# Expert phase: deferring the scaling of the first row half's output into the next job, with new buffers and shifted semaphore counts

A Trainium2 kernel in raw Bass, reviewed for correctness before it was run.

## The reference

~~~python
import math
import jax, jax.numpy as jnp
from jax import lax
import numpy as np
D_MODEL = 1024
BATCH = 1
SEQ = 1024
DEPTH = 1
N_META = 16
BLK = 128
WINDOW = 128
ROPE_THETA = 10000.0
EPS = 1e-6
NEG_INF = -1e30
SWA_HQ = 8
SWA_HKV = 2
SWA_G = SWA_HQ // SWA_HKV
SWA_DH = 64
DIFF_H = 8
DIFF_DQ = 32
DIFF_DV = 2 * DIFF_DQ
IN_WIDTHS = (SWA_HQ * SWA_DH, SWA_HKV * SWA_DH, SWA_HKV * SWA_DH,
             DIFF_H * 2 * DIFF_DQ, DIFF_H * 2 * DIFF_DQ, DIFF_H * DIFF_DV)
IN_WIDTH = 2304
MIX_WIDTH = SWA_HQ * SWA_DH + DIFF_H * DIFF_DV
N_EXPERTS = 32
TOP_K = 4
D_FF = D_MODEL
SWIGLU_LIMIT = 7.0
SWIGLU_ALPHA = 1.702
MOE_BLK = 128
kernel_name = "hymba_swa_sink_diffattn_gptoss_moe"
def _rmsnorm(x, g, eps=EPS):
    xf = x.astype(jnp.float32)
    y = xf * lax.rsqrt(jnp.mean(xf * xf, axis=-1, keepdims=True) + eps)
    return (y * g.astype(jnp.float32)).astype(x.dtype)
def _rope(x, pos):
    d = x.shape[-1]
    inv = ROPE_THETA ** (-jnp.arange(0, d, 2, dtype=jnp.float32) / d)
    ang = pos.astype(jnp.float32)[:, None] * inv[None, :]
    cos = jnp.cos(ang)[None, :, None, :]
    sin = jnp.sin(ang)[None, :, None, :]
    xf = x.astype(jnp.float32)
    x1, x2 = xf[..., : d // 2], xf[..., d // 2:]
    out = jnp.concatenate([x1 * cos - x2 * sin, x2 * cos + x1 * sin], axis=-1)
    return out.astype(x.dtype)
def _band(t):
    pad = [(0, 0)] * t.ndim
    pad[1] = (1, 1)
    tp = jnp.pad(t, pad)
    return jnp.concatenate([tp[:, :-2], tp[:, 1:-1], tp[:, 2:]], axis=2)
def _swa_sink_attention(q, k, v, sink, pos):
    B, L = q.shape[0], q.shape[1]
    P = BLK - N_META
    nb = (L + P) // BLK
    front = ((0, 0), (P, 0), (0, 0), (0, 0))
    qb = jnp.pad(q, front).reshape(B, nb, BLK, SWA_HKV, SWA_G, SWA_DH)
    kb = jnp.pad(k, front).reshape(B, nb, BLK, SWA_HKV, SWA_DH)
    vb = jnp.pad(v, front).reshape(B, nb, BLK, SWA_HKV, SWA_DH)
    k_band, v_band = _band(kb), _band(vb)
    k_meta, v_meta = k[:, :N_META], v[:, :N_META]
    pb = jnp.concatenate([jnp.full((P,), -1, jnp.int32), pos]).reshape(nb, BLK)
    pbp = jnp.pad(pb, ((1, 1), (0, 0)), constant_values=-1)
    p_band = jnp.concatenate([pbp[:-2], pbp[1:-1], pbp[2:]], axis=1)
    band_ok = (p_band[:, None, :] >= N_META) & (jnp.abs(pb[:, :, None] - p_band[:, None, :]) <= WINDOW)
    scale = SWA_DH ** -0.5
    s_meta = jnp.einsum('bnqhgd,bkhd->bnhgqk', qb, k_meta, preferred_element_type=jnp.float32) * scale
    s_band = jnp.einsum('bnqhgd,bnkhd->bnhgqk', qb, k_band, preferred_element_type=jnp.float32) * scale
    s_band = jnp.where(band_ok[None, :, None, None], s_band, NEG_INF)
    s_sink = jnp.broadcast_to(sink.astype(jnp.float32).reshape(1, 1, SWA_HKV, SWA_G, 1, 1),
                              s_meta.shape[:-1] + (1,))
    probs = jax.nn.softmax(jnp.concatenate([s_meta, s_band, s_sink], axis=-1), axis=-1).astype(v.dtype)
    o = (jnp.einsum('bnhgqk,bkhd->bnqhgd', probs[..., :N_META], v_meta)
         + jnp.einsum('bnhgqk,bnkhd->bnqhgd', probs[..., N_META:N_META + 3 * BLK], v_band))
    return o.reshape(B, nb * BLK, SWA_HQ * SWA_DH)[:, P:]
def _diff_attention(q1, q2, k1, k2, v, lam):
    B, L = q1.shape[0], q1.shape[1]
    nq = -(-L // BLK)
    pad_q = ((0, 0), (0, nq * BLK - L), (0, 0), (0, 0))
    def to_blocks(t):
        return jnp.moveaxis(jnp.pad(t, pad_q).reshape(B, nq, BLK, DIFF_H, DIFF_DQ), 1, 0)
    scale = DIFF_DQ ** -0.5
    def one_block(qs):
        a, b = qs
        p1 = jax.nn.softmax(jnp.einsum('bqhd,bkhd->bhqk', a, k1, preferred_element_type=jnp.float32) * scale, axis=-1)
        p2 = jax.nn.softmax(jnp.einsum('bqhd,bkhd->bhqk', b, k2, preferred_element_type=jnp.float32) * scale, axis=-1)
        return jnp.einsum('bhqk,bkhd->bqhd', (p1 - lam * p2).astype(v.dtype), v)
    o = lax.map(one_block, (to_blocks(q1), to_blocks(q2)))
    return jnp.moveaxis(o, 0, 1).reshape(B, nq * BLK, DIFF_H, DIFF_DV)[:, :L]
def _clamped_swiglu(a):
    glu, lin = a[..., :D_FF], a[..., D_FF:]
    glu = jnp.minimum(glu, SWIGLU_LIMIT)
    lin = jnp.clip(lin, -SWIGLU_LIMIT, SWIGLU_LIMIT)
    return glu * jax.nn.sigmoid(SWIGLU_ALPHA * glu) * (lin + 1.0)
def _moe(h, w_router, b_router, w_mlp1, b_mlp1, w_mlp2, b_mlp2):
    T, D = h.shape
    logits = (h @ w_router + b_router).astype(jnp.float32)
    top_val, top_idx = lax.top_k(logits, TOP_K)
    gates = jax.nn.softmax(top_val, axis=-1)
    A = T * TOP_K
    flat_e = top_idx.reshape(A)
    flat_tok = jnp.arange(A, dtype=jnp.int32) // TOP_K
    flat_gate = gates.reshape(A)
    order = jnp.argsort(flat_e)
    e_sorted = flat_e[order]
    counts = jnp.bincount(flat_e, length=N_EXPERTS).astype(jnp.int32)
    padded = (counts + MOE_BLK - 1) // MOE_BLK * MOE_BLK
    pad_end = jnp.cumsum(padded)
    pad_start = pad_end - padded
    start = jnp.cumsum(counts) - counts
    dest = pad_start[e_sorted] + (jnp.arange(A, dtype=jnp.int32) - start[e_sorted])
    n_blocks = -(-A // MOE_BLK) + N_EXPERTS
    n_slots = n_blocks * MOE_BLK
    slot_tok = jnp.full((n_slots,), T, jnp.int32).at[dest].set(flat_tok[order])
    slot_gate = jnp.zeros((n_slots,), jnp.float32).at[dest].set(flat_gate[order])
    block_start = jnp.arange(n_blocks, dtype=jnp.int32) * MOE_BLK
    block_expert = jnp.minimum(jnp.searchsorted(pad_end, block_start, side='right'), N_EXPERTS - 1)
    h_ext = jnp.concatenate([h, jnp.zeros((1, D), h.dtype)], axis=0)
    xs = h_ext[slot_tok].reshape(n_blocks, MOE_BLK, D)
    def expert_block(args):
        xb, e = args
        a = xb @ w_mlp1[e] + b_mlp1[e]
        return _clamped_swiglu(a) @ w_mlp2[e] + b_mlp2[e]
    ys = lax.map(expert_block, (xs, block_expert)).reshape(n_slots, D)
    ys = ys * slot_gate[:, None].astype(ys.dtype)
    return jax.ops.segment_sum(ys, slot_tok, num_segments=T + 1)[:T]
def setup_inputs(seed: int = 0) -> dict:
    key = jax.random.key(seed)
    ks = jax.random.split(key, 24)
    f32 = jnp.float32
    def nrm(k, shape, s):
        return jax.random.normal(k, shape, f32) * s
    def gain(k, shape):
        return 1.0 + 0.05 * jax.random.normal(k, shape, f32)
    return {
        "x": nrm(ks[0], (BATCH, SEQ, D_MODEL), 1.0),
        "meta_tokens": nrm(ks[1], (N_META, D_MODEL), 1.0),
        "g_attn": gain(ks[2], (DEPTH, D_MODEL)),
        "w_in": nrm(ks[3], (DEPTH, D_MODEL, IN_WIDTH), D_MODEL ** -0.5),
        "g_q_swa": gain(ks[4], (DEPTH, SWA_DH)),
        "g_k_swa": gain(ks[5], (DEPTH, SWA_DH)),
        "g_q_diff": gain(ks[6], (DEPTH, DIFF_DQ)),
        "g_k_diff": gain(ks[7], (DEPTH, DIFF_DQ)),
        "sink_swa": nrm(ks[8], (DEPTH, SWA_HQ), 0.5),
        "lambda_q1": nrm(ks[9], (DEPTH, DIFF_DQ), 0.1),
        "lambda_k1": nrm(ks[10], (DEPTH, DIFF_DQ), 0.1),
        "lambda_q2": nrm(ks[11], (DEPTH, DIFF_DQ), 0.1),
        "lambda_k2": nrm(ks[12], (DEPTH, DIFF_DQ), 0.1),
        "g_diff_head": gain(ks[13], (DEPTH, DIFF_DV)),
        "w_out": nrm(ks[14], (DEPTH, MIX_WIDTH, D_MODEL), MIX_WIDTH ** -0.5),
        "g_ffn": gain(ks[15], (DEPTH, D_MODEL)),
        "w_router": nrm(ks[16], (DEPTH, D_MODEL, N_EXPERTS), D_MODEL ** -0.5),
        "b_router": nrm(ks[17], (DEPTH, N_EXPERTS), 0.01),
        "w_mlp1": nrm(ks[18], (DEPTH, N_EXPERTS, D_MODEL, 2 * D_FF), D_MODEL ** -0.5),
        "b_mlp1": nrm(ks[19], (DEPTH, N_EXPERTS, 2 * D_FF), 0.02),
        "w_mlp2": nrm(ks[20], (DEPTH, N_EXPERTS, D_FF, D_MODEL), D_FF ** -0.5),
        "b_mlp2": nrm(ks[21], (DEPTH, N_EXPERTS, D_MODEL), 0.02),
    }
def reference(x, meta_tokens, g_attn, w_in, g_q_swa, g_k_swa, g_q_diff, g_k_diff, sink_swa,
              lambda_q1, lambda_k1, lambda_q2, lambda_k2, g_diff_head, w_out, g_ffn,
              w_router, b_router, w_mlp1, b_mlp1, w_mlp2, b_mlp2):
    B = x.shape[0]
    meta = jnp.broadcast_to(meta_tokens.astype(x.dtype)[None], (B, N_META, D_MODEL))
    h = jnp.concatenate([meta, x], axis=1)
    L = h.shape[1]
    pos = jnp.arange(L, dtype=jnp.int32)
    offs = [0]
    for w in IN_WIDTHS:
        offs.append(offs[-1] + w)
    for l in range(DEPTH):
        lambda_init = 0.8 - 0.6 * math.exp(-0.3 * l)
        u = _rmsnorm(h, g_attn[l])
        proj = u @ w_in[l]
        qa, ka, va, qd, kd, vd = [proj[..., offs[i]:offs[i + 1]] for i in range(6)]
        qa = _rope(_rmsnorm(qa.reshape(B, L, SWA_HQ, SWA_DH), g_q_swa[l]), pos)
        ka = _rope(_rmsnorm(ka.reshape(B, L, SWA_HKV, SWA_DH), g_k_swa[l]), pos)
        va = va.reshape(B, L, SWA_HKV, SWA_DH)
        out_a = _swa_sink_attention(qa, ka, va, sink_swa[l], pos)
        qd = qd.reshape(B, L, DIFF_H, 2, DIFF_DQ)
        kd = kd.reshape(B, L, DIFF_H, 2, DIFF_DQ)
        q1 = _rope(_rmsnorm(qd[..., 0, :], g_q_diff[l]), pos)
        q2 = _rope(_rmsnorm(qd[..., 1, :], g_q_diff[l]), pos)
        k1 = _rope(_rmsnorm(kd[..., 0, :], g_k_diff[l]), pos)
        k2 = _rope(_rmsnorm(kd[..., 1, :], g_k_diff[l]), pos)
        vd = vd.reshape(B, L, DIFF_H, DIFF_DV)
        lam = (jnp.exp(jnp.sum(lambda_q1[l].astype(jnp.float32) * lambda_k1[l].astype(jnp.float32)))
               - jnp.exp(jnp.sum(lambda_q2[l].astype(jnp.float32) * lambda_k2[l].astype(jnp.float32)))
               + lambda_init)
        od = _diff_attention(q1, q2, k1, k2, vd, lam)
        out_b = (_rmsnorm(od, g_diff_head[l], 1e-5) * (1.0 - lambda_init)).reshape(B, L, DIFF_H * DIFF_DV)
        mixed = jnp.concatenate([out_a, out_b], axis=-1)
        h = h + mixed @ w_out[l]
        v = _rmsnorm(h, g_ffn[l]).reshape(B * L, D_MODEL)
        y = _moe(v, w_router[l], b_router[l], w_mlp1[l], b_mlp1[l], w_mlp2[l], b_mlp2[l])
        h = h + y.reshape(B, L, D_MODEL)
    return h[:, N_META:]
_drawn_inputs = setup_inputs
def setup_inputs(seed=0):
    import zlib
    import numpy as np
    out = dict(_drawn_inputs(seed))
    spreads = {}
    factors = {'g_q_swa': 5.522,
     'g_k_swa': 3.717,
     'sink_swa': 8.0,
     'lambda_q2': 3.492,
     'b_mlp1': 5.73,
     'b_mlp2': 6.584}
    for name, (base, spread) in spreads.items():
        noise = np.random.default_rng([zlib.crc32(name.encode()), seed]).standard_normal(out[name].shape)
        drawn = base * np.exp(spread * noise) if base else spread * noise
        out[name] = __import__('jax').numpy.asarray(drawn.astype(out[name].dtype))
    for name, factor in factors.items():
        out[name] = (out[name] * factor).astype(out[name].dtype)
    return out
~~~

## The kernel before

This version passed the check below.

Parts that the change does not touch are left out, as marked.

~~~python
import math
from contextlib import ExitStack
import numpy as np
import concourse.bass as bass
from concourse import mybir
F32 = mybir.dt.float32
F32R = mybir.dt.float32r
I32 = mybir.dt.int32
U32 = mybir.dt.uint32
ALU = mybir.AluOpType
ACT = mybir.ActivationFunctionType
AX = mybir.AxisListType
P = 128
D = 1024
KC = D // P
SEQ = 1024
NT = SEQ // P
N_META = 16
KEYS = SEQ + N_META
EPS = 1e-6
EPS_HEAD = 1e-5
HQ, HKV, DH = 8, 2, 64
G = HQ // HKV
HD, DQ, DV = 8, 32, 64
LAMBDA_INIT = 0.8 - 0.6 * math.exp(0.0)
QA, KA, VA, QD, KD, VD, IN_W = 0, 512, 640, 768, 1280, 1792, 2304
R_KA, R_QD, R_KD, R_W = 512, 640, 1152, 1664
RC = R_W // P
N_EXP, TOP_K = 32, 4
LIMIT, ALPHA = 7.0, 1.702
GLU_LIMIT = LIMIT / (1.0 + math.exp(-ALPHA * LIMIT))
CAP = SEQ
JOB = 2 * P
FEW = P // 2
MAX_JOBS = N_EXP + SEQ * TOP_K // JOB - 1
NJ = 64
NEG = -1e30
# ... lines 38 to 47 left out
def project(nc, a, v_all, ident, early_win, qk_dram):
    with ExitStack() as ctx:
        sb = lambda n, s, d=F32: ctx.enter_context(nc.sbuf_tensor(n, s, d))
        used = []
        def sem(n):
            used.append(nc.alloc_semaphore(n + "_in"))
            return used[-1]
        T = NT + 1
        RAW, RING, GW = 4, 13, 512
        LENT = early_win.SLOTS
        LATE = 2 * KC - RING
        groups = [(VD, VD + 512, None, 0, 0), (QD, QD + 512, R_QD, DQ, 0), (KD, KD + 512, R_KD, DQ, 1),
                  (QA, QA + 512, 0, DH, 0), (KA, KA + 256, R_KA, DH, 1)]
        NG = len(groups)
# ... lines 62 to 64 left out
        NI = len(items)
        first_of = [min(i for i in range(NI) if items[i][0] == g) for g in range(NG)]
        last_of = [max(i for i in range(NI) if items[i][0] == g) for g in range(NG)]
        FH = first_of[1]
        early_win.stores = [32 * ((NI - FH + 1 - i) // 2) for i in range(2)]
        NP = NG * KC
# ... lines 71 to 94 left out
        ptu = ctx.enter_context(nc.psum_tensor("ptu", [P, 2, 512], F32))
        ptq = ctx.enter_context(nc.psum_tensor("ptq", [P, 2, 512], F32))
        pp = ctx.enter_context(nc.psum_tensor("pp", [P, 4, 512], F32))
# ... lines 98 to 285 left out
        def _(dve):
# ... lines 287 to 326 left out
            def rotate(i):
# ... lines 328 to 340 left out
                dve.tensor_tensor(o[:, :, 0, :], x[:, :, 0, :], y[:, :, 1, :], ALU.subtract).then_inc(ro_done, 1)
                dve.tensor_tensor(o[:, :, 1, :], x[:, :, 1, :], y[:, :, 0, :], ALU.add).then_inc(ro_done, 1)
            def low_qk(i):
                h = i - FH
# ... lines 345 to 408 left out
        def _(pe):
# ... lines 410 to 426 left out
            def products(i, k0, k1):
# ... lines 428 to 430 left out
                for k in range(k0, k1):
# ... lines 432 to 437 left out
                    if i == last_of[g] and k < LATE:
                        ins.then_inc(w_used, 1)
                if k1 == KC:
                    ins.then_inc(proj_ps, 1)
# ... lines 442 to 462 left out
C_ID, C_TRI, C_EXP, C_BASE, C_JOB, C_STEP, C_W = 0, 128, 256, 288, 320, 384, 388
class FirstWindow:
    TILES, SLOTS = 2, 4
    NK = (TILES + 1) * P
    LOADS = 2 + 8
    def __init__(self, nc, ctx):
        sb = lambda n, s, d=F32: ctx.enter_context(nc.sbuf_tensor(n, s, d))
        sem = lambda n: ctx.enter_context(nc.semaphore(n))
# ... lines 471 to 497 left out
class FirstPieces:
    SLOTS = 4
    def __init__(self, nc, ctx):
        self.raw = ctx.enter_context(nc.sbuf_tensor("raw_first", [P, self.SLOTS, 2048], F32, side="right"))
        self.landed = [ctx.enter_context(nc.semaphore(f"w_landed{i}")) for i in range(self.SLOTS)]
# ... lines 503 to 510 left out
class FirstRows:
    def __init__(self, nc, ctx):
        sb = lambda n, s, d=F32: ctx.enter_context(nc.sbuf_tensor(n, s, d))
        sem = lambda n: ctx.enter_context(nc.semaphore(n))
# ... lines 515 to 520 left out
class RouteWeights:
    LOADS = 8
    def __init__(self, nc, ctx, first):
        sb = lambda n, s, d=F32: ctx.enter_context(nc.sbuf_tensor(n, s, d, side="right"))
# ... lines 525 to 533 left out
        self.landed = ctx.enter_context(nc.semaphore("route_landed"))
# ... lines 535 to 546 left out
class HeadNorm:
    AHEAD = 2
    def __init__(self, nc, ctx, mixed, weights):
        sb = lambda n, s, d=F32: ctx.enter_context(nc.sbuf_tensor(n, s, d, side="right"))
        sem = lambda n: ctx.enter_context(nc.semaphore(n))
# ... lines 552 to 566 left out
    def heads(self, dve, step, t):
# ... lines 568 to 570 left out
        if t >= 1:
            dve.wait_ge(self.head_done, t)
        dve.tensor_reduce(self.hs[:, :], self.hsq[:, :].rearrange("p (h d) -> p h d", d=DV), AX.X, ALU.add).then_inc(self.hs_done, 1)
        dve.wait_ge(self.hstd_done, t + 1)
        step(dve.reciprocal(self.hr[:, :], self.hr[:, :]))
        step(dve.tensor_tensor(v, v, self.hr[:, :].unsqueeze(2).broadcast_to((P, HD, DV)), ALU.mult))
        dve.tensor_tensor(v, v, self.gd[:, :].unsqueeze(1).broadcast_to((P, HD, DV)), ALU.mult).then_inc(self.head_done, 1)
class DiffStacks:
    def __init__(self, nc, ctx, ident, early_win):
        sb = lambda n, s, d=F32: ctx.enter_context(nc.sbuf_tensor(n, s, d))
        sem = lambda n: ctx.enter_context(nc.semaphore(n))
# ... lines 582 to 596 left out
def attend_diff(nc, a, v_all, mixed, qk_dram, early_win, stacks, weights, norm):
    with ExitStack() as ctx:
        sb = lambda n, s, d=F32: ctx.enter_context(nc.sbuf_tensor(n, s, d))
        sem = lambda n: ctx.enter_context(nc.semaphore(n))
        ps = lambda n, s: ctx.enter_context(nc.psum_tensor(n, s, F32))
# ... lines 602 to 619 left out
        S = lambda i: s_ps[i][:, :, :].rearrange("p b n -> p (b n)")
# ... lines 621 to 628 left out
        U = HD * NT
        NG = U // 4
        LAG = 7
        STEPS = U + LAG + 2
# ... lines 633 to 650 left out
        def _(act):
# ... lines 652 to 665 left out
            def copy_meta(g):
                act.wait_ge(m_ready, 4 * g + 4)
                if g >= 2:
                    act.wait_ge(o_ready, g - 1)
                act.copy(pt[0:N_META, g % 2, 8, :], o_ps[0:N_META, :]).then_inc(m_copied, 1)
            def copy_second(u):
                act.wait_ge(t_ready, 2 * u + 2)
# ... lines 673 to 676 left out
            for n in range(STEPS):
# ... lines 678 to 680 left out
                if g is not None:
                    act.wait_ge(o_ready, g + 1)
                    if g >= 1:
                        act.wait_ge(x_ready, use_of[("back", g - 1)] + 1)
                    act.copy(ot[:, :], o_ps[DV:P, :]).then_inc(ot_done, 1)
                if 2 <= n <= U + 1:
                    copy_first(n - 2)
# ... lines 688 to 698 left out
        def _(dve):
            step = chained(dve, dve_chain)
            dve.wait_ge(const_landed, 16 * 4)
            for i in range(2):
                dve.tensor_tensor_reduce(lam[:, 2 * i, :], lam[:, 2 * i, :], lam[:, 2 * i + 1, :], 1.0, 0.0,
                                         ALU.mult, ALU.add, lw[:, i:i + 1]).then_inc(lam_dots, 1)
            dve.memset(zero[:, :], 0.0)
            dve.wait_ge(lam_exp, 1)
            step(dve.tensor_tensor(lw[:, 4:5], lw[:, 3:4], lw[:, 2:3], ALU.subtract))
            dve.tensor_scalar(lw[:, 5:6], lw[:, 4:5], -LAMBDA_INIT, None, ALU.add).then_inc(lam_done, 1)
            dve.wait_ge(lam_done, 1)
            def meta_scores(h):
# ... lines 711 to 716 left out
            def maximum(n, i):
# ... lines 718 to 724 left out
                dve.tensor_tensor_reduce(e[:, n % 2, i, 0:SEQ], S(i), zero[:, :], -1.0, meta_nm[:, (n // NT) % 2, at:at + 1],
                                         ALU.add, ALU.min, nm[:, k:k + 1]).then_inc(nm_ready, 1)
            def invert(u):
                dve.wait_ge(exp_done, 2 * u + 2)
# ... lines 729 to 731 left out
            def combine_halves(u):
# ... lines 733 to 737 left out
                dve.scalar_tensor_tensor(out=dsb[:, b, :], in0=e[:, b, 1, :], scalar=ratio[:, b:b + 1],
                                         in1=e[:, b, 0, :], op0=ALU.mult, op1=ALU.add).then_inc(combined, 1)
            def store_out(g):
                h, t0 = g // 2, 4 * (g % 2)
# ... lines 742 to 860 left out
def attend_window(nc, a, v_all, ident, mixed, qk_dram, early_win, first, stacks):
    with ExitStack() as ctx:
        sb = lambda n, s, d=F32: ctx.enter_context(nc.sbuf_tensor(n, s, d))
        sem = lambda n: ctx.enter_context(nc.semaphore(n))
        ps = lambda n, s: ctx.enter_context(nc.psum_tensor(n, s, F32))
        BW = 3 * P + N_META
# ... lines 867 to 892 left out
        U = NT * HKV
# ... lines 894 to 995 left out
        def _(dve):
            step = chained(dve, dve_chain)
            dve.wait_ge(early_win.mask_landed, 16 * 2)
            for n in range(U + 3):
                if n < U:
# ... lines 1001 to 1006 left out
                    for j in range(G):
                        dve.wait_ge(s_ready, G * n + j + 1)
                        dve.tensor_tensor_reduce(sm[:, b, j, 0:w], s_ps[:, j, 0:w], mask, 1.0, NEG,
                                                 ALU.add, ALU.max, mx[:, b, j:j + 1]).then_inc(masked, 1)
                    dve.wait_ge(masked, G * (n + 1))
                    step(dve.tensor_tensor(mx[:, b, :], mx[:, b, :], sink[:, g * G:(g + 1) * G], ALU.max))
# ... lines 1013 to 1033 left out
        def _(act):
            for n in range(U + 2):
# ... lines 1036 to 1048 left out
                if n >= 2:
                    u = n - 2
                    act.wait_ge(o_ready, u + 1)
                    if u >= 2:
                        act.wait_ge(ob_ready, u - 1)
                    act.copy(ot[:, u % 2, :], o_ps[0:DV, :]).then_inc(ot_done, 1)
def route(nc, a, mixed, gates, picks, jobs, rows1, sums, v_dram, slot_dram, weights, norm):
    with ExitStack() as ctx:
        sb = lambda n, s, d=F32: ctx.enter_context(nc.sbuf_tensor(n, s, d))
        sem = lambda n: ctx.enter_context(nc.semaphore(n))
        ps = lambda n, s: ctx.enter_context(nc.psum_tensor(n, s, F32))
# ... lines 1060 to 1091 left out
        HIGH, LOW = slice(N_EXP, 2 * N_EXP), slice(2 * N_EXP, 3 * N_EXP)
# ... lines 1093 to 1114 left out
        NL = RouteWeights.LOADS
# ... lines 1116 to 1177 left out
        def _(act):
            def copy_mt(t):
                act.wait_ge(tm_ready, t + 1)
                if t >= 2:
                    act.wait_ge(o_ready, 2 * (t - 1))
                act.copy(mt_hi[:, t % 2, :, :], turned()).then_inc(mt_high, 1)
            def high_w(i):
                k, n = piece(i)
                act.copy(wo_hi[:, k, n], w_sb[:, k, n]).then_inc(wo_high, 1)
            def high_gates(u):
                act.wait_ge(gt_ready, u + 1)
                act.copy(gates_p[:, u, :], gt_ps).then_inc(gt_high, 1)
            act.wait_ge(landed, 16 * NL)
            for i in range(2):
# ... lines 1192 to 1195 left out
            for t in range(NT + 3):
# ... lines 1197 to 1200 left out
                if 1 <= t <= NT:
                    u = t - 1
                    for b in range(2):
                        act.wait_ge(tv_ready, 2 * u + b + 1)
                        if b == 0 and u >= 1:
                            act.wait_ge(r_ready, u)
                        act.copy(vt[:, 4 * b:4 * b + 4, :], tv_bank(u, b).rearrange("p (c n) -> p c n", n=P)).then_inc(vt_done, 1)
                if t + 2 < NT:
                    norm.std(act, t + 2)
# ... lines 1210 to 1217 left out
                if t == 2:
                    act.wait_ge(b2_landed, 64)
                    act.copy(b2_p[:, :], b2[:, :]).then_inc(b2_high, 1)
                if 1 <= t <= NT:
                    u = t - 1
# ... lines 1223 to 1225 left out
        def _(dve):
# ... lines 1227 to 1236 left out
            def residual(t, b):
                dve.wait_ge(x_sem[t % 2], 16 * (t // 2 + 1))
                dve.wait_ge(o_ready, 2 * t + b + 1)
                dve.tensor_tensor(h2(t)[:, 512 * b:512 * b + 512], o_ps[:, 2 * (t % 2) + b, :],
                                  xs[:, t % 2, 512 * b:512 * b + 512], ALU.add).then_inc(h2_done, 1)
            def normalise(t):
                dve.wait_ge(std_done, t + 1)
# ... lines 1244 to 1246 left out
            def choose(u):
# ... lines 1248 to 1256 left out
                step(ins)
                dve.tensor_reduce(sel[:, :], chosen[:, :, :].rearrange("p k e -> p e k"), AX.X, ALU.add).then_inc(sel_done, 1)
            def place(u):
                dve.wait_ge(gates_exp, u + 1)
# ... lines 1261 to 1274 left out
                dve.tensor_reduce(dense[:, u % 2, :, :], share[:, :, :].rearrange("p k e -> p e k").unsqueeze(1)
                                  .broadcast_to((P, 3, N_EXP, TOP_K)), AX.X, ALU.add).then_inc(dense_done, 1)
            def low_gates(u):
                dve.wait_ge(gt_high, u + 1)
                dve.tensor_tensor(gates_p[HIGH, u, :], gt_ps[HIGH, :], gates_p[HIGH, u, :].bitcast(F32), ALU.subtract
                                  ).then_inc(gt_low, 1)
            def add_row(u):
                dve.wait_ge(row_ready, u + 1)
                dve.wait_ge(v_done, u + 1)
                dve.tensor_tensor(h2(u).rearrange("p (b n) -> p b n", n=512), row_bank(u),
                                  h2(u).rearrange("p (b n) -> p b n", n=512), ALU.add).then_inc(row_added, 1)
            low_w(0)
            copy_mt(0)
# ... lines 1288 to 1322 left out
            step(dve.tensor_scalar(ej[:, 0, 0:4], cst[0:N_EXP, C_STEP:C_STEP + 4], ec[:, 2:3], None, ALU.is_lt))
            dve.tensor_reduce(ec[:, 1:2], ej[:, 0, 0:4], AX.X, ALU.add).then_inc(jobs_step, 1)
            dve.wait_ge(jobs_step, 1)
            dve.wait_ge(cnt_ready, 2)
# ... lines 1327 to 1463 left out
def experts(nc, a, first, rows1, jobs, v_dram, slot_dram, sums):
    with ExitStack() as ctx:
        sb = lambda n, s, d=F32: ctx.enter_context(nc.sbuf_tensor(n, s, d))
        sem = lambda n: ctx.enter_context(nc.semaphore(n))
        ps = lambda n, s: ctx.enter_context(nc.psum_tensor(n, s, F32))
        NP = 12
        RAW, SPL, AHEAD, OWN = 6, 4, 3, 3
        PK = KC // 2
        later = sb("raw_later", [P, RAW - first.SLOTS, PK * 512])
        whi = sb("whi", [P, SPL, PK * 512], F32R)
        wlo = sb("wlo", [P, SPL, PK * 512], F32R)
        xg = rows1.xg
        xt_hi = sb("xt_hi", [P, 2, KC, P], F32R)
        xt_lo = sb("xt_lo", [P, 2, KC, P], F32R)
        ht_hi = sb("ht_hi", [P, 2, KC, P], F32R)
        ht_lo = sb("ht_lo", [P, 2, KC, P], F32R)
        sg = sb("sg", [P, 2, 512])
        lin = sb("lin", [P, 2, 512])
        low = sb("low_rows", [FEW, 512])
        gf = sb("g_few", [FEW, 512])
        hh = sb("hh", [P, 2, 512])
        ys = sb("ys", [P, 2, D])
        b1 = sb("b1", [P, 2 * D])
        idn = rows1.idn
        idm = sb("idm", [P, 2, 2], U32)
        idc = sb("idc", [P, 2, 2], U32)
        ident = rows1.ident
        gl_ps = ps("gl_ps", [P, 2, 2, 512])
        y_ps = ps("y_ps", [P, 2, 512])
        t_ps = ps("t5_ps", [P, 2, 512])
        G, LIN = 0, 1
        w_landed = [*first.landed, *[sem(f"w_landed{i}") for i in range(first.SLOTS, RAW)]]
        def raw(k):
            s = k % RAW
            return first.raw[:, s, :] if s < first.SLOTS else later[:, s - first.SLOTS, :]
        hi_done, lo_done, w_used = sem("hi_split"), sem("lo_split"), sem("w_used")
        b1_landed, b1_spread, b1_used = sem("b1_landed"), sem("b1_spread"), sem("b1_used")
        pair = lambda n: [sem(n + "_a"), sem(n + "_b")]
        half0_ready = sem("half0_ready")
        g_in, g_out, l_in, l_out, y_out = pair("g_read"), pair("gated"), pair("l_read"), pair("clamped"), pair("y_read")
        h_ready = pair("h_ready")
        t_ready, t_hi, t_lo = pair("t_ready"), pair("t_hi"), pair("t_lo")
        x0_ready, x0_hi, x0_lo = sem("x0_turned"), sem("x0_hi"), sem("x0_lo")
        x1_ready, x1_hi, x1_lo = sem("x1_turned"), sem("x1_hi"), sem("x1_lo")
        low_in, gf_in = sem("low_rows_in"), sem("few_summed")
        y_stored, x_landed = pair("y_stored"), rows1.x_landed
        idx_landed, idx_held, idx_kept = sem("idx_landed"), sem("idx_held"), sem("idx_kept")
        dve_chain = sem("dve_chain5")
        passed = sem("wait_passed")
        block = ctx.enter_context(nc.Block())
        w1 = a["w_mlp1"][0].rearrange("e (h k p) n -> e h p k n", h=2, p=P)
        w2 = a["w_mlp2"][0].rearrange("e (c k p) n -> e c p k n", c=4, p=P)
        L = bass.ds
        def job_value(eng, row, j, top):
            return eng.value_load(jobs[0:1, row, L(j, 1)], min_val=0, max_val=top)
        def job_count(eng):
            return eng.value_load(jobs[0:1, 3, 0:1], min_val=1, max_val=MAX_JOBS)
# ... lines 1521 to 1531 left out
        DONE = (1, 3, 5, 7, 11)
        def await_bank(eng, j, k, half, kind):
            if half == 0 and kind != "one":
                eng.wait_ge(half0_ready, j * len(DONE) + (DONE.index(k) + 2))
            else:
                eng.wait_ge(w_used, j * NP + (SPL + k + 1))
        @block.sync
        def _(sp):
# ... lines 1540 to 1556 left out
            with sp.Fori(0, n) as j:
                e = job_value(sp, 0, j, N_EXP - 1)
                nxt = job_value(sp, 0, j + 1, N_EXP - 1)
                for k in range(RAW, NP + RAW):
                    sp.wait_ge(hi_done, j * NP + (k - RAW + 1))
                    sp.wait_ge(lo_done, j * NP + (k - RAW + 1))
                    load(k, e if k < NP else nxt)
                sp.wait_ge(b1_used, j + 1)
# ... lines 1565 to 1573 left out
        def _(pool):
            def load_idx(j):
                base = job_value(pool, 1, j, N_EXP * CAP - JOB)
                src = slot_dram[L(base, JOB), :].rearrange("(h p) c -> p h c", p=P)
                pool.dma_start(idn[:, :, :], src).then_inc(idx_landed, 16)
            def gather(half):
                pool.indirect_dma_start(out=xg[:, half, :], out_offset=None, in_=v_dram[:, :],
                                        in_offset=bass.IndirectOffsetOnAxis(ap=idn[:, half, 0:1], axis=0),
                                        bounds_check=SEQ - 1, oob_is_err=False).then_inc(x_landed[half], 16)
            def keep(to, of, done):
                pool.tensor_copy(to[:, :, 0], of[:, :, 0]).then_inc(done, 1)
                pool.tensor_copy(to[:, :, 1].bitcast(F32), of[:, :, 1].bitcast(F32)).then_inc(done, 1)
            pool.wait_ge(rows1.idx_first, 16)
            for half in range(2):
                gather(half)
            for half in (1, 0):
                pool.memset(ys[:, half, :], 0.0).then_inc(y_out[half], 1)
            pool.wait_ge(b1_landed, 16)
            pool.partition_broadcast(b1[:, :], b1[0:1, :], channels=P).then_inc(b1_spread, 1)
            for half in range(2):
                pool.wait_ge(x_landed[half], 16)
            pool.wait_ge(rows1.last_stored, 16 * 2)
            keep(idc, idn, idx_kept)
            pool.wait_ge(idx_kept, 2)
            load_idx(1)
            pool.wait_ge(idx_landed, 16)
            pool.wait_ge(x0_ready, 1)
            gather(0)
            n = job_count(pool)
            with pool.Fori(0, n) as j:
                pool.wait_ge(x1_ready, j + 2)
                pool.sem_inc(passed, 1)
                gather(1)
                pool.wait_ge(idx_kept, j * 2 + 2)
                pool.sem_inc(passed, 1)
                keep(idm, idn, idx_held)
                for half in range(2):
                    pool.wait_ge(x_landed[half], j * 16 + 32)
                pool.wait_ge(idx_held, j * 2 + 2)
                pool.sem_inc(passed, 1)
                load_idx(j + 2)
                pool.wait_ge(idx_landed, j * 16 + 32)
                pool.wait_ge(x0_ready, j + 2)
                pool.sem_inc(passed, 1)
                gather(0)
                pool.wait_ge(b1_landed, j * 16 + 32)
                pool.sem_inc(passed, 1)
                pool.partition_broadcast(b1[:, :], b1[0:1, :], channels=P).then_inc(b1_spread, 1)
                for half in range(2):
                    pool.wait_ge(y_out[half], j + 2)
                    pool.sem_inc(passed, 1)
                    pool.indirect_dma_start(out=sums[:, :],
                                            out_offset=bass.IndirectOffsetOnAxis(ap=idc[:, half, 0:1], axis=0),
                                            in_=ys[:, half, :], in_offset=None, bounds_check=SEQ - 1,
                                            oob_is_err=False, compute_op=ALU.add).then_inc(y_stored[half], 16)
                for half in range(2):
                    pool.wait_ge(y_stored[half], j * 16 + 16)
                pool.sem_inc(passed, 1)
                keep(idc, idm, idx_kept)
            pool.wait_ge(x_landed[0], n * 16 + 32)
            pool.wait_ge(x_landed[1], n * 16 + 16)
            pool.wait_ge(idx_landed, n * 16 + 16)
            pool.sem_inc(passed, 1)
        @block.scalar
        def _(act):
            act.preload_act_table(ACT.Gelu_apprx_sigmoid)
            act.sem_inc(g_out[0], 1)
            act.sem_inc(g_out[1], 1)
            act.sem_inc(t_hi[1], 1)
            act.sem_inc(x1_hi, 1)
            def split(j, k):
                act.wait_ge(w_landed[k % RAW], j * 32 + 16 * (k // RAW + 1))
                act.wait_ge(w_used, j * NP + (k + 1))
                act.copy(whi[:, k % SPL, :], raw(k)).then_inc(hi_done, 1)
            def glu(j, c, half, kind):
                m = FEW if half and kind == "few" else P
                act.wait_ge(g_in[half], j * 2 + (c + 2))
                act.activation(sg[0:m, half, :], sg[0:m, half, :], ACT.Gelu_apprx_sigmoid).then_inc(g_out[half], 1)
            def low_glu(j, c):
                await_bank(act, j, 4 * c + 1, 1, "few")
                act.wait_ge(gf_in, j * 6 + (2 * c + 1))
                act.copy(low[:, :], gl_ps[FEW:P, G, 1, :]).then_inc(low_in, 1)
            def low_lin(j, c):
                await_bank(act, j, 4 * c + 3, 1, "few")
                act.wait_ge(gf_in, j * 6 + (2 * c + 2))
                act.copy(low[:, :], gl_ps[FEW:P, LIN, 1, :]).then_inc(low_in, 1)
            def keep_h(j, c, half, kind):
                m = FEW if half and kind == "few" else P
                act.wait_ge(t_ready[half], j * 2 + (c + 2))
                act.copy(ht_hi[:, half, 4 * c:4 * c + 4, 0:m], cols4(t_ps[:, half, :])[:, :, 0:m]).then_inc(t_hi[half], 1)
            def keep_x0(j):
                act.wait_ge(x0_ready, j + 1)
                act.copy(xt_hi[:, 0, :, :], t_ps[:, :, :].rearrange("p b (k m) -> p (b k) m", m=P)).then_inc(x0_hi, 1)
            def keep_x1(j, kind):
                act.wait_ge(x1_ready, j + 2)
                if kind == "few":
                    act.copy(xt_hi[:, 1, :, 0:FEW], t_ps[:, 1, :].rearrange("p (k m) -> p k m", m=FEW)).then_inc(x1_hi, 1)
                else:
                    act.copy(xt_hi[:, 1, :, :], t_ps[:, :, :].rearrange("p b (k m) -> p (b k) m", m=P)).then_inc(x1_hi, 1)
            def finish(j, half, kind):
                await_bank(act, j, NP - 1, half, kind)
                act.wait_ge(idx_kept, j * 2 + 2)
                if half and kind == "few":
                    for q in range(2):
                        act.wait_ge(gf_in, j * 6 + (5 + q))
                        act.copy(low[:, :], gl_ps[FEW:P, q, 1, :]).then_inc(low_in, 1)
                    return
                for q in range(2):
                    src = y_ps[:, q, :] if half == 0 else gl_ps[:, q, 1, :]
                    ins = act.activation(ys[:, half, 512 * q:512 * q + 512], src, ACT.Copy,
                                         scale=idc[:, half, 1:2].bitcast(F32))
                ins.then_inc(y_out[half], 1)
            def body(j, kind):
                halves = (0,) if kind == "one" else (0, 1)
                if kind == "one":
                    act.wait_ge(x1_hi, j + 1)
                    act.wait_ge(t_hi[1], j * 2 + 1)
                    act.wait_ge(g_out[1], j * 2 + 1)
                    act.wait_ge(y_out[1], j + 1)
                    act.sem_inc(x1_hi, 1)
                    act.sem_inc(t_hi[1], 2)
                    act.sem_inc(g_out[1], 2)
                    act.sem_inc(y_out[1], 1)
                if kind != "few":
                    act.wait_ge(low_in, j * 6 + 1)
                    act.sem_inc(low_in, 6)
                if kind != "one":
                    keep_x1(j, kind)
                for k in range(NP):
                    if k == 10 and kind == "one":
                        keep_x0(j + 1)
                    split(j, k + AHEAD)
                    if k in (1, 5) and kind == "few":
                        low_glu(j, k // 4)
                    if k in (2, 6):
                        for half in halves:
                            glu(j, k // 4, half, kind)
                    if k in (3, 7) and kind == "few":
                        low_lin(j, k // 4)
                    if k == 5:
                        for half in halves:
                            keep_h(j, 0, half, kind)
                    if k == 8:
                        if kind != "one":
                            keep_x0(j + 1)
                        for half in halves:
                            keep_h(j, 1, half, kind)
                for half in halves:
                    finish(j, half, kind)
            for k in range(AHEAD):
                split(0, k)
            keep_x0(0)
            act.sem_inc(low_in, 1)
            n = job_count(act)
            with act.Fori(0, n) as j:
                turn(act, body, j)
        @block.vector
        def _(dve):
            for half in range(2):
                dve.sem_inc(g_in[half], 1)
                dve.sem_inc(l_in[half], 1)
                dve.sem_inc(l_out[half], 1)
            dve.sem_inc(h_ready[0], 1)
            dve.sem_inc(h_ready[1], 1)
            dve.sem_inc(t_lo[1], 1)
            dve.sem_inc(x1_lo, 1)
            dve.sem_inc(gf_in, 1)
            def split(j, k):
                dve.wait_ge(hi_done, j * NP + (k + 1))
                dve.tensor_tensor(wlo[:, k % SPL, :], raw(k), whi[:, k % SPL, :].bitcast(F32), ALU.subtract
                                  ).then_inc(lo_done, 1)
            def hidden(j, c, half, rows):
                dve.wait_ge(g_out[half], j * 2 + (c + 2))
                dve.wait_ge(t_ready[half], j * 2 + (c + 1))
                dve.scalar_tensor_tensor(out=hh[0:rows, half, :], in0=sg[0:rows, half, :], scalar=GLU_LIMIT,
                                         in1=lin[0:rows, half, :], op0=ALU.min, op1=ALU.mult).then_inc(h_ready[half], 1)
            def clamp(j, c, half, rows):
                dve.wait_ge(l_in[half], j * 2 + (c + 2))
                dve.tensor_scalar(lin[0:rows, half, :], lin[0:rows, half, :], LIMIT + 1.0, 1.0 - LIMIT, ALU.min, ALU.max
                                  ).then_inc(l_out[half], 1)
                dve.wait_ge(l_out[half], j * 2 + (c + 2))
                hidden(j, c, half, rows)
            def glu_bias(j, c, half, kind):
                if c == 0 and half == 0:
                    dve.wait_ge(b1_spread, j + 1)
                await_bank(dve, j, 4 * c + 1, half, kind)
                dve.wait_ge(h_ready[half], j * 2 + (c + 1))
                dve.tensor_tensor(sg[:, half, :], gl_ps[:, G, half, :], b1[:, 512 * c:512 * c + 512], ALU.add
                                  ).then_inc(g_in[half], 1)
            def linear(j, c, half, kind):
                await_bank(dve, j, 4 * c + 3, half, kind)
                dve.scalar_tensor_tensor(out=lin[:, half, :], in0=gl_ps[:, LIN, half, :], scalar=1.0,
                                         in1=b1[:, D + 512 * c:D + 512 * c + 512], op0=ALU.add, op1=ALU.add).then_inc(l_in[half], 1)
                clamp(j, c, half, P)
            def few_glu(j, c):
                dve.wait_ge(low_in, j * 6 + (2 * c + 2))
                dve.wait_ge(h_ready[1], j * 2 + (c + 1))
                dve.tensor_tensor(gf[:, :], low[:, :], b1[0:FEW, 512 * c:512 * c + 512], ALU.add).then_inc(gf_in, 1)
                dve.wait_ge(gf_in, j * 6 + (2 * c + 2))
                dve.tensor_tensor(sg[0:FEW, 1, :], gl_ps[0:FEW, G, 1, :], gf[:, :], ALU.add).then_inc(g_in[1], 1)
            def few_linear(j, c):
                dve.wait_ge(low_in, j * 6 + (2 * c + 3))
                dve.wait_ge(g_in[1], j * 2 + (c + 2))
                dve.scalar_tensor_tensor(out=gf[:, :], in0=low[:, :], scalar=1.0, in1=b1[0:FEW, D + 512 * c:D + 512 * c + 512],
                                         op0=ALU.add, op1=ALU.add).then_inc(gf_in, 1)
                dve.wait_ge(gf_in, j * 6 + (2 * c + 3))
                dve.tensor_tensor(lin[0:FEW, 1, :], gl_ps[0:FEW, LIN, 1, :], gf[:, :], ALU.add).then_inc(l_in[1], 1)
                clamp(j, c, 1, FEW)
            def keep_h(j, c, half, kind):
                dve.wait_ge(t_hi[half], j * 2 + (c + half + 1))
                src = cols4(t_ps[:, half, :])
                if half and kind == "few":
                    dve.tensor_tensor(ht_hi[:, 1, 4 * c:4 * c + 4, FEW:P], src[:, :, 0:FEW],
                                      ht_hi[:, 1, 4 * c:4 * c + 4, 0:FEW].bitcast(F32), ALU.subtract).then_inc(t_lo[1], 1)
                else:
                    dve.tensor_tensor(ht_lo[:, half, 4 * c:4 * c + 4, :], src,
# ... lines 1790 to 1793 left out
                                  xt_hi[:, 0, :, :].bitcast(F32), ALU.subtract).then_inc(x0_lo, 1)
            def keep_x1(j, kind):
                dve.wait_ge(x1_hi, j + 2)
                if kind == "few":
                    dve.tensor_tensor(xt_hi[:, 1, :, FEW:P], t_ps[:, 1, :].rearrange("p (k m) -> p k m", m=FEW),
                                      xt_hi[:, 1, :, 0:FEW].bitcast(F32), ALU.subtract).then_inc(x1_lo, 1)
                else:
                    dve.tensor_tensor(xt_lo[:, 1, :, :], t_ps[:, :, :].rearrange("p b (k m) -> p (b k) m", m=P),
                                      xt_hi[:, 1, :, :].bitcast(F32), ALU.subtract).then_inc(x1_lo, 1)
            def few_finish(j):
                for q in range(2):
                    dve.wait_ge(low_in, j * 6 + (6 + q))
                    dve.tensor_tensor(ys[0:FEW, 1, 512 * q:512 * q + 512], gl_ps[0:FEW, q, 1, :], low[:, :], ALU.add
                                      ).then_inc(gf_in, 1)
                dve.wait_ge(gf_in, j * 6 + 7)
                dve.wait_ge(idx_kept, j * 2 + 2)
                dve.tensor_scalar(ys[0:FEW, 1, :], ys[0:FEW, 1, :], idc[0:FEW, 1, 1:2].bitcast(F32), None, ALU.mult
                                  ).then_inc(y_out[1], 1)
            def body(j, kind):
                halves = (0,) if kind == "one" else (0, 1)
                if kind == "one":
                    dve.wait_ge(x1_lo, j + 1)
                    dve.wait_ge(t_lo[1], j * 2 + 1)
                    dve.wait_ge(l_out[1], j * 2 + 1)
                    dve.wait_ge(h_ready[1], j * 2 + 1)
                    dve.sem_inc(x1_lo, 1)
                    dve.sem_inc(t_lo[1], 2)
                    dve.sem_inc(g_in[1], 2)
# ... lines 1822 to 1824 left out
                if kind != "few":
                    dve.wait_ge(gf_in, j * 6 + 1)
                    dve.sem_inc(gf_in, 6)
                if kind != "one":
# ... lines 1829 to 1863 left out
        def _(pe):
# ... lines 1865 to 1899 left out
            def first(j, k, half, few):
                part, c = (k // 2) % 2, k // 4
                bank = gl_ps[:, part, half, :]
                if k % 2 == 0:
                    pe.wait_ge((g_in, l_in)[part][half], j * 2 + (c + 1))
                    if half == 1 and c == 0:
                        pe.wait_ge(y_out[1], j + 1)
                for i in range(PK):
                    ins = product(bank, xt_hi, xt_lo, half, PK * (k % 2) + i, k % SPL, 512 * i, few,
# ... lines 1909 to 1912 left out
            def second(j, k, half, few):
                if k == 8:
                    pe.wait_ge(y_out[half], j + 1)
                    if half == 1:
                        pe.wait_ge(g_in[1], j * 2 + 3)
# ... lines 1918 to 1925 left out
            def have(j, k):
                pe.wait_ge(hi_done, j * NP + (k + 1))
                pe.wait_ge(lo_done, j * NP + (k + 1))
            def body(j, kind):
                halves = (0,) if kind == "one" else (0, 1)
# ... lines 1931 to 1939 left out
                if kind == "one":
                    ins.then_inc(w_used, 1)
                    have(j, 1)
                    first(j, 1, 0, few).then_inc(w_used, 1)
                else:
                    transpose_x1(j, kind)
                    have(j, 1)
                    first(j, 1, 0, few).then_inc(half0_ready, 1)
                    pe.wait_ge(x1_lo, j + 2)
                    first(j, 0, 1, few).then_inc(w_used, 1)
                    first(j, 1, 1, few).then_inc(w_used, 1)
                for k in range(2, NP):
                    have(j, k)
                    for half in halves:
                        ins = (first if k < 8 else second)(j, k, half, few)
                        if half == halves[-1]:
                            ins.then_inc(w_used, 1)
                        elif k in DONE:
                            ins.then_inc(half0_ready, 1)
# ... lines 1959 to 1976 left out
def build(nc, a, out):
    dram = lambda n, s, d=F32: nc.dram_tensor(n, s, d, kind="Internal").ap()
# ... lines 1979 to 1982 left out
    with nc.sbuf_tensor("gates", [P, NT, TOP_K], F32) as gates, nc.sbuf_tensor("jobs", [1, 4, NJ], I32) as jobs, \
            nc.sbuf_tensor("picks", [P, NT, TOP_K], F32) as picks, ExitStack() as whole:
        with ExitStack() as late:
            with ExitStack() as early:
                v_all = early.enter_context(nc.sbuf_tensor("v_all", [P, NT + 1, 640], F32))
                ident = early.enter_context(nc.sbuf_tensor("ident", [P, P], F32))
# ... lines 1989 to 1991 left out
                mixed = late.enter_context(nc.sbuf_tensor("mixed", [P, NT, D], F32, side="right"))
# ... lines 1993 to 2027 left out
_INS = ["x", "meta_tokens", "g_attn", "w_in", "g_q_swa", "g_k_swa", "g_q_diff", "g_k_diff", "sink_swa",
        "lambda_q1", "lambda_k1", "lambda_q2", "lambda_k2", "g_diff_head", "w_out", "g_ffn",
        "w_router", "b_router", "w_mlp1", "b_mlp1", "w_mlp2", "b_mlp2"]
def kernel(**inputs):
# ... lines 2032 to 2037 left out
    aps = {n[3:]: nc.dram_tensor(n, v.shape, mybir.dt.from_np(v.dtype), kind="ExternalInput").ap()
           for n, v in arrays.items()}
    out = nc.dram_tensor("out_h", (1, SEQ, D), F32, kind="ExternalOutput").ap()
# ... lines 2041 to 2044 left out
~~~

## The change

The scalar engine used to end each job by waiting for the last products and then scaling the first row half of the output, and in kind "two" the second half too. The change moves the first half's scaling to just after the first weight split of the next job, with one more call after the loop, so that the scalar engine does not stall at the end of a job. A cleared `y_ps` stands in for the job before the first, and `idx_kept` starts one higher so that the wait for the previous job's index rows is `j * 2 + 1`. For jobs whose second half has few rows, the upper sums go to their own two-slot buffer `low_y`, so both copies can run without waiting for each other.

~~~diff
--- before.py
+++ after.py
@@ -1479,8 +1479,9 @@
         ht_lo = sb("ht_lo", [P, 2, KC, P], F32R)
         sg = sb("sg", [P, 2, 512])
         lin = sb("lin", [P, 2, 512])
         low = sb("low_rows", [FEW, 512])
+        low_y = sb("low_sums", [FEW, 2, 512])
         gf = sb("g_few", [FEW, 512])
         hh = sb("hh", [P, 2, 512])
         ys = sb("ys", [P, 2, D])
         b1 = sb("b1", [P, 2 * D])
@@ -1504,9 +1505,9 @@
         h_ready = pair("h_ready")
         t_ready, t_hi, t_lo = pair("t_ready"), pair("t_hi"), pair("t_lo")
         x0_ready, x0_hi, x0_lo = sem("x0_turned"), sem("x0_hi"), sem("x0_lo")
         x1_ready, x1_hi, x1_lo = sem("x1_turned"), sem("x1_hi"), sem("x1_lo")
-        low_in, gf_in = sem("low_rows_in"), sem("few_summed")
+        low_in, gf_in, y_cleared = sem("low_rows_in"), sem("few_summed"), sem("y_cleared")
         y_stored, x_landed = pair("y_stored"), rows1.x_landed
         idx_landed, idx_held, idx_kept = sem("idx_landed"), sem("idx_held"), sem("idx_kept")
         dve_chain = sem("dve_chain5")
         passed = sem("wait_passed")
@@ -1585,17 +1586,16 @@
                 pool.tensor_copy(to[:, :, 1].bitcast(F32), of[:, :, 1].bitcast(F32)).then_inc(done, 1)
             pool.wait_ge(rows1.idx_first, 16)
             for half in range(2):
                 gather(half)
-            for half in (1, 0):
-                pool.memset(ys[:, half, :], 0.0).then_inc(y_out[half], 1)
+            pool.memset(ys[:, 1, :], 0.0).then_inc(y_out[1], 1)
             pool.wait_ge(b1_landed, 16)
             pool.partition_broadcast(b1[:, :], b1[0:1, :], channels=P).then_inc(b1_spread, 1)
             for half in range(2):
                 pool.wait_ge(x_landed[half], 16)
             pool.wait_ge(rows1.last_stored, 16 * 2)
             keep(idc, idn, idx_kept)
-            pool.wait_ge(idx_kept, 2)
+            pool.wait_ge(idx_kept, 3)
             load_idx(1)
             pool.wait_ge(idx_landed, 16)
             pool.wait_ge(x0_ready, 1)
             gather(0)
@@ -1603,9 +1603,9 @@
             with pool.Fori(0, n) as j:
                 pool.wait_ge(x1_ready, j + 2)
                 pool.sem_inc(passed, 1)
                 gather(1)
-                pool.wait_ge(idx_kept, j * 2 + 2)
+                pool.wait_ge(idx_kept, j * 2 + 3)
                 pool.sem_inc(passed, 1)
                 keep(idm, idn, idx_held)
                 for half in range(2):
                     pool.wait_ge(x_landed[half], j * 16 + 32)
@@ -1636,8 +1636,9 @@
             pool.sem_inc(passed, 1)
         @block.scalar
         def _(act):
             act.preload_act_table(ACT.Gelu_apprx_sigmoid)
+            act.sem_inc(idx_kept, 1)
             act.sem_inc(g_out[0], 1)
             act.sem_inc(g_out[1], 1)
             act.sem_inc(t_hi[1], 1)
             act.sem_inc(x1_hi, 1)
@@ -1669,21 +1670,28 @@
                 if kind == "few":
                     act.copy(xt_hi[:, 1, :, 0:FEW], t_ps[:, 1, :].rearrange("p (k m) -> p k m", m=FEW)).then_inc(x1_hi, 1)
                 else:
                     act.copy(xt_hi[:, 1, :, :], t_ps[:, :, :].rearrange("p b (k m) -> p (b k) m", m=P)).then_inc(x1_hi, 1)
-            def finish(j, half, kind):
-                await_bank(act, j, NP - 1, half, kind)
-                act.wait_ge(idx_kept, j * 2 + 2)
-                if half and kind == "few":
-                    for q in range(2):
-                        act.wait_ge(gf_in, j * 6 + (5 + q))
-                        act.copy(low[:, :], gl_ps[FEW:P, q, 1, :]).then_inc(low_in, 1)
-                    return
+            def scaled(j, half):
                 for q in range(2):
                     src = y_ps[:, q, :] if half == 0 else gl_ps[:, q, 1, :]
                     ins = act.activation(ys[:, half, 512 * q:512 * q + 512], src, ACT.Copy,
                                          scale=idc[:, half, 1:2].bitcast(F32))
                 ins.then_inc(y_out[half], 1)
+            def finish_last(j):
+                act.wait_ge(w_used, j * NP + SPL)
+                act.sem_inc(passed, 1)
+                act.wait_ge(idx_kept, j * 2 + 1)
+                scaled(j, 0)
+            def finish_second(j, kind):
+                await_bank(act, j, NP - 1, 1, kind)
+                if kind == "few":
+                    act.wait_ge(gf_in, j * 6 + 5)
+                    for q in range(2):
+                        act.copy(low_y[:, q, :], gl_ps[FEW:P, q, 1, :]).then_inc(low_in, 1)
+                else:
+                    act.wait_ge(idx_kept, j * 2 + 3)
+                    scaled(j, 1)
             def body(j, kind):
                 halves = (0,) if kind == "one" else (0, 1)
                 if kind == "one":
                     act.wait_ge(x1_hi, j + 1)
@@ -1702,8 +1710,10 @@
                 for k in range(NP):
                     if k == 10 and kind == "one":
                         keep_x0(j + 1)
                     split(j, k + AHEAD)
+                    if k == 0:
+                        finish_last(j)
                     if k in (1, 5) and kind == "few":
                         low_glu(j, k // 4)
                     if k in (2, 6):
                         for half in halves:
@@ -1717,17 +1727,20 @@
                         if kind != "one":
                             keep_x0(j + 1)
                         for half in halves:
                             keep_h(j, 1, half, kind)
-                for half in halves:
-                    finish(j, half, kind)
+                if kind != "one":
+                    finish_second(j, kind)
             for k in range(AHEAD):
                 split(0, k)
             keep_x0(0)
             act.sem_inc(low_in, 1)
+            act.wait_ge(y_cleared, 1)
+            act.wait_ge(idx_kept, 3)
             n = job_count(act)
             with act.Fori(0, n) as j:
                 turn(act, body, j)
+            finish_last(n)
         @block.vector
         def _(dve):
             for half in range(2):
                 dve.sem_inc(g_in[half], 1)
@@ -1737,8 +1750,9 @@
             dve.sem_inc(h_ready[1], 1)
             dve.sem_inc(t_lo[1], 1)
             dve.sem_inc(x1_lo, 1)
             dve.sem_inc(gf_in, 1)
+            dve.memset(y_ps[:, :, :], 0.0).then_inc(y_cleared, 1)
             def split(j, k):
                 dve.wait_ge(hi_done, j * NP + (k + 1))
                 dve.tensor_tensor(wlo[:, k % SPL, :], raw(k), whi[:, k % SPL, :].bitcast(F32), ALU.subtract
                                   ).then_inc(lo_done, 1)
@@ -1802,12 +1816,12 @@
                                       xt_hi[:, 1, :, :].bitcast(F32), ALU.subtract).then_inc(x1_lo, 1)
             def few_finish(j):
                 for q in range(2):
                     dve.wait_ge(low_in, j * 6 + (6 + q))
-                    dve.tensor_tensor(ys[0:FEW, 1, 512 * q:512 * q + 512], gl_ps[0:FEW, q, 1, :], low[:, :], ALU.add
+                    dve.tensor_tensor(ys[0:FEW, 1, 512 * q:512 * q + 512], gl_ps[0:FEW, q, 1, :], low_y[:, q, :], ALU.add
                                       ).then_inc(gf_in, 1)
                 dve.wait_ge(gf_in, j * 6 + 7)
-                dve.wait_ge(idx_kept, j * 2 + 2)
+                dve.wait_ge(idx_kept, j * 2 + 3)
                 dve.tensor_scalar(ys[0:FEW, 1, :], ys[0:FEW, 1, :], idc[0:FEW, 1, 1:2].bitcast(F32), None, ALU.mult
                                   ).then_inc(y_out[1], 1)
             def body(j, kind):
                 halves = (0,) if kind == "one" else (0, 1)
~~~

## The check

The check is the build for the chip, then a run in the instruction-level simulator with its race detector on. The run must end, and the outputs must be finite and agree with the reference within bounds. The ways it can end:

A. it passes
B. a data race: two accesses to the same memory (SBUF, PSUM or DRAM) that nothing orders, a PSUM bank conflict among them
C. a semaphore race: a wait that different increments can meet, or an increment or clear that is not ordered with a wait and can change what the wait sees
D. deadlock or hang: instructions wait on each other for ever, whether the build finds the cycle, the simulator stops, or the run times out
E. NaN or inf turns up in an output or on the way
F. wrong values: finite, but they differ from the reference by more than the check allows
G. a read of memory that was never written or still holds another tile's data, or an access out of bounds
H. the build refuses the kernel: no space, an operand or instruction that the hardware rules do not allow, or a check of the builder such as low-precision accumulation
I. the chip stops the program with an error

## The review, before the run

**`y_ps`.** `dve.memset(y_ps[:, :, :], 0.0).then_inc(y_cleared, 1)` is ordered before `finish_last(0)` by `act.wait_ge(y_cleared, 1)`. PE writes the banks again at k = 8 after `pe.wait_ge(y_out[half], j + 1)`. `y_out[0]` reaches j + 1 only when `finish_last(j)` has read the banks. The read itself waits for `w_used >= j * NP + SPL`, which covers every product of job j-1, and `split(j, 3)` has already waited for the same value. Safe.

**`y_out[0]` counts.** The memset of half 0 is gone, and `finish_last(0..n)` gives n + 1 increments. Pool's trip j waits for j + 2, which is `finish_last(j + 1)`. The last trip is served by `finish_last(n)` after the loop. Totals match the old version.

**`idx_kept` counts.** ACT adds 1, the first `keep` adds 2, and each Pool trip adds 2. So `idc` holds job j at 2j + 3. `finish_last(j)` needs job j-1, which is 2j + 1. At j = 0 the wait for 1 is harmless, because ACT has already waited for 3. The next `keep` into `idc` needs `y_out[0] >= j + 2` and `y_out[1] >= j + 2`, so no reader of `idc` on ACT or DVE is overtaken; the scatters' own reads of `idc` are covered by the `y_stored` waits before it.

**Deadlock.** Pool trip j-1 now ends after `finish_last(j)`, early in job j. Job j's x1, its b1 and the x0 of job j+1 are all requested before the scatter in that trip. `finish_last(j)` itself needs only Pool trip j-2. No cycle.

**`ys[:, 0, :]`.** `finish_last(j)` overwrites job j-2's rows. The wait for 2j + 1 follows the `y_stored` waits of trip j-2. Safe.

**`ys[:, 1, :]`, full second half.** `finish_second` waits for `idx_kept >= j * 2 + 3`, after job j-1's scatter has completed. Safe.

**`ys[:, 1, :]`, kind "few".** This place deserves the least trust. DVE's `few_finish(j)` writes `ys[0:FEW, 1, ...]` with `tensor_tensor` after waiting only for `low_in >= j * 6 + (6 + q)`. Its `dve.wait_ge(idx_kept, j * 2 + 3)` stands after both writes and covers only the final multiply.

In the old code ACT's `finish` waited for `idx_kept >= j * 2 + 2` before branching on "few". `low_in` therefore carried the completion of job j-1's scatter to DVE. The new "few" branch of `finish_second` waits only for the bank and for `gf_in >= j * 6 + 5`.

Take j = 1, kind "few":
- Pool trip 0 scatters job 0 from `ys[:, 1, :]` once `y_out[0] >= 2` and `y_out[1] >= 2`. In job 1 that completion reaches other engines only through `y_stored`, then `keep`, then `idx_kept` = 5.
- ACT in job 1 waits for `idx_kept >= 3` in `finish_last(1)`, and nothing later raises that.
- `gf_in` comes from DVE and `w_used` from PE. The x0, x1 and b1 data used by job 1 were requested before the scatter.
- So DVE's first write to `ys[0:64, 1, 0:512]` has no path from the end of the DMA read.

The scatter probably finishes long before in time, but nothing orders the two. Kind "few" should occur: 4096 assignments over 32 experts average 128 rows, so counts of 129 to 192 are common. Job 0 escapes, because the Pool memset is ordered through PE's `y_out[1]` wait.

**`low_y` and `low`.** `gf_in >= j * 6 + 5` also covers the previous `few_finish`, so `low_y` is free. `low_in` reaches 6j + 6 and 6j + 7 as DVE expects. ACT's q = 1 copy and DVE's q = 0 read are in different banks.

**`passed`.** ACT now also increments it; no visible wait uses it.

**Space and operands.** `low_y` adds 4 KiB per partition, for a total near 190 KiB by the visible tensors. The Trainium skill's SBUF page gives about 208 KiB usable. The fp32 memset of PSUM by VectorE is allowed.

**Numerics.** Zero times a finite gate is zero, and that first result is overwritten before any scatter reads it.

Chances: A 0.13, B 0.74, C 0.04, D 0.03, E 0.01, F 0.02, G 0.01, H 0.02, I 0.00.

Forecast: B

## The result

The version failed with a data race.

~~~text
RaceCondition: Single-core race (core 0)
WRITE(ys) without proper synchronization with prior op READ(ys) that updates y_stored_b to 32, but this WRITE only waited on y_stored_b >= 16. The prior op is SDMA packets on SWDGE queue 0 (qPoolDynamic) engines 0,1,2,3,4,5,6,7,8,9,10,11,12,13,14,15 (#46 on engine 0).
Prior Instruction I-10955 :  PL DMACopy out=[dt.float32@out_h_set:[[1024, 1024], [1, 1024]]] in=[dt.float32@ys_set+1024:[[2048, 128], [1, 1024]], dt.uint32@idc_set+2:[[4, 128], [1, 1]], R[Pool_val_1023_10953]] queue=qPoolDynamic mode=Copy oob_is_err=False cce_op=AluOpType.add single_packet=False ant_dge_precooked=False  update:S[y_stored_b]+=16
Current Instruction I-11729 : DVE TensorTensor wait:S[low_rows_in]>=R[DVE_tmp_11726] out=[dt.float32@ys_set+1024:[[2048, 64], [1, 512]]] in=[dt.float32@gl_ps_set+512:[[2048, 64], [1, 512]], dt.float32@low_sums_set:[[1024, 64], [1, 512]]] op=AluOpType.add  update:S[few_summed]++1
~~~

## The repair

A later version passed the same check. Against the failing version:

~~~diff
--- before.py
+++ after.py
@@ -1678,24 +1678,24 @@
                                          scale=idc[:, half, 1:2].bitcast(F32))
                 ins.then_inc(y_out[half], 1)
             def finish_last(j):
                 act.wait_ge(w_used, j * NP + SPL)
                 act.sem_inc(passed, 1)
                 act.wait_ge(idx_kept, j * 2 + 1)
                 scaled(j, 0)
             def finish_second(j, kind):
                 await_bank(act, j, NP - 1, 1, kind)
+                act.wait_ge(idx_kept, j * 2 + 3)
                 if kind == "few":
                     act.wait_ge(gf_in, j * 6 + 5)
                     for q in range(2):
                         act.copy(low_y[:, q, :], gl_ps[FEW:P, q, 1, :]).then_inc(low_in, 1)
                 else:
-                    act.wait_ge(idx_kept, j * 2 + 3)
                     scaled(j, 1)
             def body(j, kind):
                 halves = (0,) if kind == "one" else (0, 1)
                 if kind == "one":
                     act.wait_ge(x1_hi, j + 1)
                     act.wait_ge(t_hi[1], j * 2 + 1)
                     act.wait_ge(g_out[1], j * 2 + 1)
                     act.wait_ge(y_out[1], j + 1)
                     act.sem_inc(x1_hi, 1)
~~~

## Which parts matter

Each of these was run through the same check:

- only the part of the repair at lines 1687 to 1687 (from `if kind == "few":`) of the failing version: passed the check
- only the part of the repair at lines 1692 to 1692 (from `act.wait_ge(idx_kept, j * 2 + 3)`) of the failing version: failed with a data race, as before

## Why

**The fault.** The change moved the wait on `idx_kept` out of the path that kind "few" takes. The old `finish` ran `act.wait_ge(idx_kept, j * 2 + 2)` before branching on `if half and kind == "few":`. The new `finish_second` has `act.wait_ge(idx_kept, j * 2 + 3)` in the `else` branch only.

That wait did two jobs. It protected ACT's own accesses, its read of `idc` and its writes to `ys`. It also carried the end of the previous job's scatter to DVE, through `low_in`. ACT's "few" branch does not read `idc`, before or after the change, so the wait looks unneeded there, but DVE still relied on the second job.

DVE's `few_finish` waits with `dve.wait_ge(low_in, j * 6 + (6 + q))` and then writes `ys[0:FEW, 1, 512 * q:512 * q + 512]`. Its own `dve.wait_ge(idx_kept, j * 2 + 3)` comes after both writes and guards only the multiply by `idc`.

**Who frees the buffer.** Pool's trip j-1 scatters `ys[:, half, :]`, waits for `y_stored[half]`, then runs `keep(idc, idm, idx_kept)`. `idx_kept` starts at 1 from ACT, gains 2 before the loop and 2 per trip. It reaches 2j + 3 only after trip j-1 has seen its scatters complete, at `y_stored` = 16j.

**The message, counted out.**
- The reported write is a DVE TensorTensor into `ys_set+1024`, 64 rows by 512, reading `gl_ps_set+512` and the first slot of `low_sums_set`. That is `few_finish` with q = 0.
- The reported read brings `y_stored_b` to 32, so it is the half 1 scatter of Pool's trip 1, which carries job 1's rows.
- DVE is credited with `y_stored_b >= 16`. The latest `idx_kept` value on its path comes from ACT's `finish_last(j)`, which waits for 2j + 1. With j = 2 that is 5, reached at the end of Pool's trip 0, after `y_stored_b` = 16.
- So the writer is job 2. It needed `idx_kept >= 7`, which stands for `y_stored_b` = 32, and had only 5. The order lags by one job.

The old code asked for 2j + 2 on a count without the extra start of 1. That value also required the second increment of trip j-1's `keep`.

**The repair.** The added line puts `act.wait_ge(idx_kept, j * 2 + 3)` ahead of the branch. ACT's copy into `low_y` then follows the end of trip j-1's scatter. The copy's `low_in` increment, 6j + 6 for q = 0, passes that order to DVE before its first write.

This line alone passed the check. It cures the fault, because it restores a real path from the DMA's completion to the write.

The other part, which removes the wait from the `else` branch, failed alone with a data race. In the full repair it only drops a duplicate. `low_y` and the changed `y_out[0]` counts needed no correction.

Moving DVE's `idx_kept` wait above the loop in `few_finish` should also order both writes (not run).

**What is not settled.** The run does not show whether the scatter and the write overlapped in time. It also does not show why no pair of job 0's scatter with job 1's write was reported; job 1 may not have been of kind "few". The failure of the second part alone is reported only as a data race, without naming the instructions.

## On a chip

It could do harm: the Trainium skill's page on DMA says that only the full completion count of the semaphore shows that a transfer is done, so a late scatter could read job 2's partial rows and add them into `sums`. By the code, the scatter may start after `finish_last` near the head of the job and the write comes at its end, so a collision needs a long delay. No chip run is shown.

## The review in hindsight

The forecast was right and so was the cause. The deciding step was comparing positions as well as values: DVE's `dve.wait_ge(idx_kept, j * 2 + 3)` "stands after both writes and covers only the final multiply". The review then asked what had ordered those writes before the change and found that "`low_in` therefore carried the completion of job j-1's scatter to DVE".

It also closed the alternative paths: `gf_in`, `w_used`, and the loads requested before the scatter.

Its worked example used j = 1, with Pool trip 0's scatter against job 1's write. The tool reported the next pair, trip 1's scatter against job 2's write. The arithmetic is the same with j raised by one, so the example is not an error.

One small weakness is the space estimate, "near 190 KiB by the visible tensors", which was not laid out tensor by tensor. The failing version did build and reach the simulator, so space was not the obstacle.

## What to carry to other kernels

When a wait is moved into one branch, list every ordering it supplied, including those that other engines inherited through a later semaphore increment. A wait in a branch that does not itself touch the guarded buffer may still be the only link between a DMA's completion and another engine's write. Check that a buffer's release is awaited before the first write to it: a correct wait placed after that write orders nothing for it. When work is deferred by one job, recount which earlier transfer each remaining wait really covers.
